# A change to a kernel

A Trainium2 kernel in raw Bass. Each change is traced through the code before it is run; then its result is given, and at the end why.

## The inputs

From the reference program:

~~~python
D_MODEL = 1024
BATCH = 1
SEQ = 512
DEPTH = 2
BLOCK = 128
A_WIDTH = D_MODEL // 2
A_HEAD_DIM = 64
A_HEADS = A_WIDTH // A_HEAD_DIM
A_KV_HEADS = A_HEADS // 4
WINDOW = 128
B_WIDTH = D_MODEL - A_WIDTH
SSM_GROUP = 16
SSM_GROUPS = B_WIDTH // SSM_GROUP
SSM_STATE = 64
DT_MIN = 0.001
DT_MAX = 0.1
C_WIDTH = D_MODEL
C_HEADS = A_HEADS
C_HEAD_DIM = C_WIDTH // C_HEADS
C_KV_HEADS = C_HEADS // 4
IDX_HEADS = 8
IDX_DIM = 64
TOPK_MAX = 256
NUM_BUCKETS = 32
REL_MAX_DIST = 1024
EPS = 1e-6
NEG_INF = -1e30
EVEN_SPLITS = (A_WIDTH, A_KV_HEADS * A_HEAD_DIM, A_KV_HEADS * A_HEAD_DIM, A_WIDTH, B_WIDTH, B_WIDTH)
ODD_SPLITS = (C_WIDTH, C_KV_HEADS * C_HEAD_DIM, C_KV_HEADS * C_HEAD_DIM, C_WIDTH,
              IDX_HEADS * IDX_DIM, IDX_DIM, IDX_HEADS)
N_EVEN = (DEPTH + 1) // 2
N_ODD = DEPTH // 2
HEAD_DIM = 64
N_HEADS_TOTAL = D_MODEL // HEAD_DIM
N_MEM_HEADS = 4
N_MIX_HEADS = N_HEADS_TOTAL - N_MEM_HEADS
D_MIX = N_MIX_HEADS * HEAD_DIM
MEM_TOKENS = 256
D_FF = 2816
def setup_inputs(seed=0):
    out = dict(first_inputs(seed))
    for name, value in second_inputs(seed + 1).items():
        if name != "x":
            out[name + "_2"] = value
    return out
def setup_inputs(seed=0):
    import zlib
    import numpy as np
    out = dict(_drawn_inputs(seed))
    spreads = {}
    factors = {'norm_g': 3.103,
     'ev_q_norm_g': 8.0,
     'ev_k_norm_g': 8.0,
     'ev_sinks': 4.864,
     'ev_ssm_log_dt': 3.827,
     'ev_ssm_a_re': 200.0,
     'ev_ssm_a_im': 3.757,
     'ev_ssm_b_re': 4.757,
     'ev_ssm_b_im': 4.728,
     'ev_ssm_c_re': 4.676,
     'ev_ssm_c_im': 4.864,
     'ev_glu_b': 8.0,
     'od_q_norm_g': 8.0,
     'od_k_norm_g': 8.0,
     'norm_mem_2': 4.65,
     'conv_b_2': 18.815,
     'norm_ffn_2': 3.645,
     'b_forget_2': 54.024}
    for name, (base, spread) in spreads.items():
        noise = np.random.default_rng([zlib.crc32(name.encode()), seed]).standard_normal(out[name].shape)
        drawn = base * np.exp(spread * noise) if base else spread * noise
        out[name] = __import__('jax').numpy.asarray(drawn.astype(out[name].dtype))
    for name, factor in factors.items():
        out[name] = (out[name] * factor).astype(out[name].dtype)
    return out
~~~

## The kernel

This version passes the check below. Parts that the changes do not touch are left out, as marked.

~~~python
import math
from contextlib import ExitStack
import numpy as np
import concourse.bass as bass
from concourse import mybir
F32 = mybir.dt.float32
F32R = mybir.dt.float32r
BF16 = mybir.dt.bfloat16
I32 = mybir.dt.int32
ALU = mybir.AluOpType
ACT = mybir.ActivationFunctionType
P = 128
S = 512
# ... lines 14 to 18 left out
BIG = 3e38
MAGIC = 12582912.0
AH, AD, AKV = 8, 64, 2
CH, CD, CKV = 8, 128, 2
IH, ID = 8, 64
TOPK = 128
G, GH, GP = 32, 16, 64
ST = G * GP // P
FH, FD = 12, 64
MH, MT = 4, 256
DFF = 2816
FC = DFF // P
NB = 32
BX = 640
C_NORM_G, C_MIX, C_MEM, C_FFN, C_GLU, C_SKIP, C_EQ, C_EK, C_OQ, C_OK = 0, 16, 32, 48, 64, 72, 76, 77, 78, 79
C_ROWS = 80
C_CONV = C_ROWS
C_MAG = C_CONV + 2 * 176
C_TURN, C_FRE, C_FIM = C_MAG + ST, C_MAG + 2 * ST, C_MAG + 3 * ST
C_COLS = C_MAG + 4 * ST
RAW, SPLIT, SLOT = 2, 3, 2048
class Signal:
    def __init__(self, ctx, nc, name):
        self.s = ctx.enter_context(nc.semaphore(name))
        self.base = 0
    def at(self, n):
        return self.base + n
    def passed(self, n):
        self.base += n
class Weights:
    def __init__(self, ctx, nc):
        self.slots = []
        self.raw = ctx.enter_context(nc.sbuf_tensor("w_raw", [P, RAW, SLOT], F32))
        self.hi = ctx.enter_context(nc.sbuf_tensor("w_hi", [P, SPLIT, SLOT], F32R))
        self.lo = ctx.enter_context(nc.sbuf_tensor("w_lo", [P, SPLIT, SLOT], F32R))
        self.loaded = [ctx.enter_context(nc.semaphore(f"w_loaded{i}")) for i in range(RAW)]
        self.hi_done = ctx.enter_context(nc.semaphore("w_hi_done"))
        self.split_done = ctx.enter_context(nc.semaphore("w_split_done"))
        self.used = ctx.enter_context(nc.semaphore("w_used"))
        self.sent = 0
        self.cut = 0
        self.arrived = [0] * RAW
        self.need = []
# ... lines 62 to 66 left out
    def load(self, sp, until):
        for n in range(self.sent, min(len(self.slots), until + RAW + SPLIT)):
            kk, nn, pieces = self.slots[n]
            if n >= RAW:
                sp.wait_ge(self.split_done, n - RAW + 1)
            dst = self.raw[:, n % RAW, 0:kk * nn].rearrange("p (k n) -> p k n", k=kk)
            for c, src in pieces:
                sp.dma_start(dst[:, :, c:c + src.shape[2]], src).then_inc(self.loaded[n % RAW], 16)
            self.sent = n + 1
    def split(self, pool, until):
        for n in range(self.cut, min(len(self.slots), until + SPLIT)):
# ... lines 78 to 80 left out
            pool.wait_ge(self.loaded[n % RAW], self.need[n])
# ... lines 82 to 85 left out
            pool.tensor_tensor(lo, raw, hi.bitcast(F32), ALU.subtract).then_inc(self.split_done, 1)
            self.cut = n + 1
    def parts(self, n):
# ... lines 89 to 91 left out
def block_kernel(nc, t, out):
    ctx = ExitStack()
    with ctx:
        sb = lambda name, shape, dt=F32: ctx.enter_context(nc.sbuf_tensor(name, shape, dt))
# ... lines 96 to 113 left out
        AW, CW, FW = AH * AD, CH * CD, FH * FD
# ... lines 115 to 136 left out
        for layer in range(2):
            w_mem_k[layer] = wide(t["w_mem_kv_2"][layer], 0, 256)
            w_mem_v[layer] = wide(t["w_mem_kv_2"][layer], 256, 256)
            w_in = (fox, dil)[layer]
            if layer == 0:
                w_forget = wide(w_in, 3 * FW, P)
            w_q[layer] = wide(w_in, 0, FW)
            w_k[layer] = wide(w_in, FW, FW)
            w_v[layer] = wide(w_in, 2 * FW, FW)
            w_qm[layer] = wide(w_in, 3 * FW + (FH if layer == 0 else 0), 256)
            w_out[layer] = deep(t["w_out_2"][layer], 0, KD)
            for part in range(2):
                first = len(W.slots)
                for i in range(part * HALF, (part + 1) * HALF):
                    up = tiles(t["w_up_2"][layer], 0, KD)
                    W.add(KD, 256, [(0, up[:, :, i * P:(i + 1) * P]), (P, up[:, :, DFF + i * P:DFF + (i + 1) * P])])
                w_up[layer, part] = first
                w_down[layer, part] = deep(t["w_down_2"][layer], part * HALF, HALF)
        h = sb("h", [P, T, D])
        x_hi = sb("x_hi", [P, KD, S], F32R)
        x_lo = sb("x_lo", [P, KD, S], F32R)
        col = sb("col", [P, C_COLS])
        ident = sb("ident", [P, P])
# ... lines 160 to 166 stand in the diff
        neg_sink = sb("neg_sink", [P, AH])
        ssm_bt = sb("ssm_bt", [P, 2, 4, P])
        ssm_ct = sb("ssm_ct", [P, 3, 4, P])
        ps = ctx.enter_context(nc.psum_tensor("ps", [P, 8, 512], F32))
        bias_rows = nc.dram_tensor("bias_rows", [2, AH, P, BX], F32, kind="Internal")
        dve_link, act_link = sig("dve_link"), sig("act_link")
        names = ("mm_done", "bank_free", "loads_in", "a_ready", "b_ready", "c_ready", "d_ready", "e_ready",
# ... lines 174 to 177 left out
        sg = {n: sig(n) for n in names}
        mm_done, bank_free, loads_in = sg["mm_done"], sg["bank_free"], sg["loads_in"]
        bias_in = (sg["bias_in"], sg["bias_in2"])
        def linker(eng, link):
            def run(ins):
                link.passed(1)
                ins.then_inc(link.s, 1)
                eng.wait_ge(link.s, link.base)
            return run
# ... lines 187 to 193 left out
        with ExitStack() as c:
            st = lambda name, shape, dt=F32: c.enter_context(nc.sbuf_tensor(name, shape, dt))
# ... lines 196 to 206 left out
            b_in = st("b_in", [P, 2, ST, GH])
# ... lines 208 to 213 left out
            zeroed, par_in, brow_ready, rows_stored = sg["a_ready"], sg["b_ready"], sg["c_ready"], sg["d_ready"]
            turned_in, par_done, dt_in, bb_ready = sg["turned"], sg["probs_ready"], sg["dt_in"], sg["e_ready"]
            a_in, c_in, rel_in, b_in_ready = sg["n_root"], sg["n_normed"], sg["n_hi"], sg["n_x"]
            bias_made = sg["n_turned"]
            n_loads = {}
            @b.sync
            def _(sp):
# ... lines 221 to 228 left out
                sp.dma_start(h[:, :, :], t["x"][0].rearrange("(t p) d -> p t d", p=P)).then_inc(loads_in.s, 16)
                W.load(sp, -SPLIT)
# ... lines 231 to 234 left out
                sp.wait_ge(loads_in.s, loads_in.at(16))
# ... lines 236 to 239 left out
            def _(act):
                def load(dst, src, arrival=par_in):
                    act.dma_start(dst, src).then_inc(arrival.s, 16)
                    n_loads[arrival] = n_loads.get(arrival, 0) + 16
                load(rel[:, :], t["rel_bias"], rel_in)
                load(bucket[:, :], t["c_bucket"], rel_in)
                load(neg_rows[:, :, :], t["c_neg_rows"], rel_in)
                load(b_in[:, 0, :, :], t["ev_ssm_b_re"][0].rearrange("(j g) p h -> (g p) j h", g=2), b_in_ready)
                load(b_in[:, 1, :, :], t["ev_ssm_b_im"][0].rearrange("(j g) p h -> (g p) j h", g=2), b_in_ready)
                load(sink_b[:, :], t["ev_sinks"].to_broadcast([P, AH]), b_in_ready)
                load(ident[:, :], t["c_ident"])
                for name, c0 in (("norm_g", C_NORM_G), ("norm_mix_2", C_MIX), ("norm_mem_2", C_MEM), ("norm_ffn_2", C_FFN)):
                    load(rows[c0:c0 + 16, :], t[name].rearrange("l (k p) -> (l k) p", p=P))
                for l in range(2):
                    load(conv_rows[:, 2 * l, :], t["conv_w_2"][l, 0:2].rearrange("j (k p) -> (j k) p", p=P))
                    load(conv_rows[0:44, 2 * l + 1, :], t["conv_w_2"][l, 2].rearrange("(k p) -> k p", p=P))
                    load(conv_rows[44:88, 2 * l + 1, :], t["conv_b_2"][l].rearrange("(k p) -> k p", p=P))
                load(rows[C_GLU:C_GLU + 8, :], t["ev_glu_b"][0].rearrange("(k p) -> k p", p=P))
                load(rows[C_SKIP:C_SKIP + 4, :], t["ev_ssm_d"][0].rearrange("(k g) h -> k (g h)", k=4))
                for c0, name in ((C_EQ, "ev_q_norm_g"), (C_EK, "ev_k_norm_g")):
                    for i in range(2):
                        load(rows[c0:c0 + 1, 64 * i:64 * i + 64], t[name])
                load(rows[C_OQ:C_OQ + 1, :], t["od_q_norm_g"])
# ... lines 263 to 269 stand in the diff
                act.wait_ge(turned_in.s, turned_in.at(1))
                act.activation(col[:, 0:C_ROWS], ps[:, 0, 0:C_ROWS], ACT.Copy).then_inc(par_done.s, 1)
                act.activation(col[:, C_CONV:C_CONV + 352], ps[:, 1, 0:352], ACT.Copy).then_inc(par_done.s, 1)
                act.wait_ge(turned_in.s, turned_in.at(3))
                for i, (part, sign) in enumerate(((0, 1.0), (0, -1.0), (1, -1.0))):
                    act.activation(ssm_ct[:, i, :, :], ps[:, 4 + part, :].rearrange("p (c n) -> p c n", c=4),
# ... lines 276 to 281 left out
            def _(pe):
                pe.wait_ge(rel_in.s, rel_in.at(n_loads[rel_in]))
                pe.matmul(ps[0:AH, 2, :], rel[:, :], bucket[:, 0:512], start=True, stop=True)
                pe.matmul(ps[0:AH, 3, 0:BX - 512], rel[:, :], bucket[:, 512:BX], start=True, stop=True).then_inc(bias_made.s, 1)
                pe.wait_ge(par_in.s, par_in.at(n_loads[par_in]))
# ... lines 287 to 306 left out
            def _(dve):
                link = linker(dve, dve_link)
# ... lines 309 to 320 left out
                ts = lambda o, a, s1, s2, op0, op1: link(dve.tensor_scalar(o, a, s1, s2, op0, op1))
# ... lines 322 to 350 left out
                tt(par[:, 1, :], r(10), r(11), ALU.subtract)
# ... lines 352 to 369 left out
                tt(r(21), r(21), r(22), ALU.subtract)
                dve.tensor_tensor(par[:, 3, :], r(21), r(17), ALU.mult).then_inc(brow_ready.s, 1)
                dve.wait_ge(par_in.s, par_in.at(n_loads[par_in]))
                dve.tensor_copy(ident_b[:, :], ident[:, :])
                dve.wait_ge(b_in_ready.s, b_in_ready.at(n_loads[b_in_ready]))
# ... lines 375 to 379 left out
                b_re, b_im = b_in[:, 0, :, :], b_in[:, 1, :, :]
                tt(bb[:, 0, :, :], fre, b_re, ALU.mult)
                tt(b_tmp[:, :, :], fim, b_im, ALU.mult)
                tt(bb[:, 0, :, :], bb[:, 0, :, :], b_tmp[:, :, :], ALU.subtract)
# ... lines 384 to 397 left out
        class Norm:
            def __init__(self, src, n_tiles, gain, hi, lo, normed, stat, dram=None):
                self.dram = dram
                self.src, self.n_tiles, self.gain, self.hi, self.lo = src, n_tiles, gain, hi, lo
                self.normed, self.stat, self.n = normed, stat, n_tiles * P
                self.root_ready, self.normed_ready, self.hi_ready = sg["n_root"], sg["n_normed"], sg["n_hi"]
                self.turned, self.x_ready = sg["n_turned"], sg["n_x"]
                self.arrived = (sg["n_in0"], sg["n_in1"])
# ... lines 406 to 409 left out
            def scalar(self, act):
                link, n = linker(act, act_link), self.n
                for i in range(self.n_tiles):
                    if self.dram is not None:
# ... lines 414 to 422 left out
            def vector(self, dve):
                link, n, stat = linker(dve, dve_link), self.n, self.stat
# ... lines 425 to 429 left out
                for k in range(KD):
                    dve.wait_ge(self.hi_ready.s, self.hi_ready.at(k + 1))
                    dve.scalar_tensor_tensor(self.lo[:, k, 0:n], ps[:, k, 0:n], col[:, self.gain + k:self.gain + k + 1],
                                             self.hi[:, k, 0:n].bitcast(F32), ALU.mult, ALU.subtract).then_inc(self.x_ready.s, 1)
# ... lines 434 to 444 left out
            def passed(self):
                if self.dram is not None:
                    for s_ in self.arrived:
                        s_.passed(16)
                for s_, k in ((self.root_ready, self.n_tiles), (self.normed_ready, self.n_tiles), (self.hi_ready, KD),
                              (self.turned, KD), (self.x_ready, KD)):
                    s_.passed(k)
        W.at_use = 0
        def project(jobs, norm, n, side=None):
            xs = (norm.hi, norm.lo)
            NBANK = 6 if side else 8
# ... lines 456 to 468 left out
            with ExitStack() as c:
                b = c.enter_context(stage())
                @b.sync
                def _(sp):
                    norm.sync(sp)
                    if side:
                        side.sync(sp)
                    W.load(sp, last)
# ... lines 477 to 480 left out
                def _(dve):
                    norm.vector(dve)
                    if side:
                        side.vector(dve)
                @b.tensor
                def _(pe):
                    norm.tensor(pe)
                    for m, (slot, j, kind, tile, _, _, cols) in enumerate(plan):
                        if m == 0 or plan[m - 1][0] != slot:
                            pe.wait_ge(W.split_done, slot + 1)
                        if side:
                            side.tensor(pe, m)
                        if m >= NBANK:
                            pe.wait_ge(bank_free.s, bank_free.at(m - NBANK + 1))
                        hi, lo = W.parts(slot)
# ... lines 496 to 507 left out
                def _(act):
                    norm.scalar(act)
                    for m, (slot, j, kind, tile, evacuate, i, cols) in enumerate(plan):
# ... lines 511 to 517 left out
                            evacuate(act, tile, i, ps[:, m % NBANK, 0:cols]).then_inc(bank_free.s, 1)
                        if side:
                            side.scalar(act, m)
            norm.passed()
            if side:
                side.passed()
            mm_done.passed(told[-1])
# ... lines 525 to 540 stand in the diff
                        act.wait_ge(self.summed.s, self.summed.at(m - 1))
                    act.wait_ge(bank_free.s, bank_free.at(m + 1))
                    act.activation(self.sq[:, m % 2, :], self.parts[m][0], ACT.Square).then_inc(self.squared.s, 1)
                if m == self.n + 3:
                    act.wait_ge(self.summed.s, self.summed.at(self.n))
                    act.activation(self.inv[0:self.rows, :], ps[0:self.rows, 6, :], ACT.Sqrt,
                                   bias=eps_col[0:self.rows, 0:1]).then_inc(self.root_ready.s, 1)
            def tensor(self, pe, m):
                i = m - 3
                if 0 <= i < self.n:
                    pe.wait_ge(self.squared.s, self.squared.at(i + 1))
                    c0 = 20 - self.per * i
                    pe.matmul(ps[0:self.rows, 6, :], head_sum[:, 0 if self.d_head == 64 else 1, c0:c0 + self.rows],
                              self.sq[:, i % 2, :], start=i == 0, stop=i == self.n - 1).then_inc(self.summed.s, 1)
                i = m - self.n - 6
# ... lines 556 to 563 stand in the diff
                              start=True, stop=True).then_inc(self.spread.s, 1)
            def vector(self, dve):
                dve.wait_ge(self.root_ready.s, self.root_ready.at(1))
                dve.reciprocal(self.inv[0:self.rows, :], self.inv[0:self.rows, :]).then_inc(self.inv_ready.s, 1)
                for i, (x, gain) in enumerate(self.parts):
                    dve.wait_ge(self.spread.s, self.spread.at(i + 1))
# ... lines 570 to 589 stand in the diff
                    act.wait_ge(bank_free.s, bank_free.at(1))
                    link(act.activation(fa[:, :], self.fz[:, :], ACT.Abs))
                    link(act.activation(fa[:, :], fa[:, :], ACT.Exp, scale=-1.0))
                    act.activation(fa[:, :], fa[:, :], ACT.Ln, bias=1.0).then_inc(self.soft_ready.s, 1)
# ... lines 594 to 607 stand in the diff
                self.tiles, self.cos, self.sin, self.swap, self.tmp, self.mask = tiles_, cos, sin, swap, tmp, mask
                self.rope_in, self.swapped, self.used = sg["b_ready"], sg["h_spread"], sg["h_used"]
            def sync(self, sp):
                for dst, src in ((self.cos, "c_rope_cos"), (self.sin, "c_rope_sin"), (self.swap, "c_rope_swap"),
                                 (self.mask, "c_dilated")):
                    sp.dma_start(dst[:, :], t[src]).then_inc(self.rope_in.s, 16)
# ... lines 614 to 624 left out
            def vector(self, dve):
                link = linker(dve, dve_link)
                dve.wait_ge(self.rope_in.s, self.rope_in.at(64))
                for i, x in enumerate(self.tiles):
                    dve.wait_ge(self.swapped.s, self.swapped.at(i + 1))
                    dve.tensor_tensor(self.tmp[:, i % 2, :], ps[:, 6 + i % 2, :], self.sin[:, :], ALU.mult).then_inc(self.used.s, 1)
                    link(dve.tensor_tensor(x, x, self.cos[:, :], ALU.mult))
                    link(dve.tensor_tensor(x, x, self.tmp[:, i % 2, :], ALU.add))
            def passed(self):
                self.rope_in.passed(64)
                self.swapped.passed(len(self.tiles))
                self.used.passed(len(self.tiles))
        def attention(heads, keys, scale, finish, sinks=None, bias_of=None, add=None, adds=lambda qb: True,
                      n_pair=2, bias_load=None):
            nh = len(heads)
            units = [(hd, qb) for hd in range(nh) for qb in range(T)]
            AHEAD, LEAD, NL = 3, 2, 4
            with ExitStack() as c:
                st = lambda name, shape, dt=F32: c.enter_context(nc.sbuf_tensor(nc.get_next_instruction_name() + name, shape, dt))
# ... lines 644 to 647 left out
                scores_done, logits_ready, probs_ready, probs_scaled = (sg[x] for x in ("scores_done", "logits_ready", "probs_ready", "probs_scaled"))
                turned, turned_copied, pv_done, out_free = (sg[x] for x in ("turned", "turned_copied", "pv_done", "out_free"))
                @b.sync
                def _(sp):
                    W.load(sp, W.at_use - 1)
                    if bias_load:
                        for hd in range(nh):
                            if hd >= 2:
                                sp.wait_ge(logits_ready.s, logits_ready.at(T * (hd - 1)))
                            bias_load(sp, hd)
# ... lines 658 to 664 left out
                def _(pe):
                    def scores(u):
                        hd, qb = units[u]
                        q, k, _ = heads[hd]
# ... lines 669 to 672 left out
                        more = add is not None and adds(qb)
                        mm = pe.matmul(o, q[:, qb * P:(qb + 1) * P], k[:, k0 * P:k1 * P], start=True, stop=not more)
                        if more:
                            mm = add(pe, hd, qb, o)
                        mm.then_inc(scores_done.s, 1)
                    def turn(u):
                        hd, qb = units[u]
# ... lines 680 to 686 left out
                    def values(hd):
                        pe.wait_ge(turned_copied.s, turned_copied.at(T * (hd + 1)))
                        pair = hd // n_pair
                        if pair >= 2 and hd % n_pair == 0:
                            pe.wait_ge(out_free.s, out_free.at(pair - 1))
                        _, _, v = heads[hd]
                        d = v(0).shape[1]
                        p0 = d * (hd % n_pair)
                        kt = max(keys(qb)[1] for qb in range(T))
                        for kb in range(kt):
                            qs = [qb for qb in range(T) if keys(qb)[0] <= kb < keys(qb)[1]]
                            a, z = qs[0] * P, (qs[-1] + 1) * P
                            mm = pe.matmul(ps[p0:p0 + d, 6 + pair % 2, a:z], v(kb), PT[:, hd % 2, kb, a:z],
# ... lines 700 to 711 left out
                def _(dve):
                    link = linker(dve, dve_link)
                    def logits(u):
                        hd, qb = units[u]
# ... lines 716 to 718 left out
                        if bias_load and qb == 0:
                            arrived = bias_in[hd % 2]
                            dve.wait_ge(arrived.s, arrived.at(16 * (hd // 2 + 1)))
# ... lines 722 to 726 left out
                    def scaled(u):
                        hd, qb = units[u]
# ... lines 729 to 745 left out
                def _(act):
                    def probs(u):
                        hd, qb = units[u]
                        act.wait_ge(logits_ready.s, logits_ready.at(u + 1))
                        w = width(qb)
                        if sinks is not None:
                            act.activation(stat[:, u % NL, 3:4], sinks[:, hd:hd + 1], ACT.Exp, scale=-1.0,
# ... lines 753 to 755 left out
                    def copy(u):
                        hd, qb = units[u]
                        if hd >= 2 and qb == 0:
                            act.wait_ge(pv_done.s, pv_done.at(hd - 1))
                        act.wait_ge(turned.s, turned.at(u + 1))
                        k0, k1 = keys(qb)
                        act.activation(PT[:, hd % 2, k0:k1, qb * P:(qb + 1) * P],
# ... lines 763 to 771 left out
            for s_, k in ((scores_done, n), (logits_ready, n), (probs_ready, n), (probs_scaled, n), (turned, n),
                          (turned_copied, n), (pv_done, nh), (out_free, nh // n_pair)):
                s_.passed(k)
            if bias_load:
                for s_ in bias_in:
                    s_.passed(16 * (nh // 2))
        def out_view(pair):
            return ps[:, 6 + pair % 2, :]
        def split_out(pair0, gate=None, n_pair=2):
            def finish(dve, pair, link):
                pv_done, out_free = sg["pv_done"], sg["out_free"]
                dve.wait_ge(pv_done.s, pv_done.at(n_pair * (pair + 1)))
                hi, lo, o = x_hi[:, pair0 + pair, :], x_lo[:, pair0 + pair, :], out_view(pair)
                if gate is None:
                    link(dve.tensor_copy(hi, o))
                    dve.tensor_tensor(lo, o, hi.bitcast(F32), ALU.subtract).then_inc(out_free.s, 1)
                else:
# ... lines 789 to 791 left out
                    dve.tensor_tensor(lo, g, hi.bitcast(F32), ALU.subtract).then_inc(out_free.s, 1)
            return finish
        def add_to_h(first, xs, k_tiles):
            groups = [(k, min(4, k_tiles - k)) for k in range(0, k_tiles, 4)]
            with ExitStack() as c:
# ... lines 797 to 799 left out
                def _(sp):
                    W.load(sp, last)
# ... lines 802 to 805 left out
                def _(pe):
                    for half in range(2):
                        for i, (k0, kk) in enumerate(groups):
                            slot = first + half * len(groups) + i
                            pe.wait_ge(W.split_done, slot + 1)
                            hi, lo = W.parts(slot)
# ... lines 812 to 830 left out
            mm_done.passed(6)
# ... lines 832 to 842 left out
        with ExitStack() as c:
            st = lambda name, shape, dt=F32: c.enter_context(nc.sbuf_tensor(name, shape, dt))
# ... lines 845 to 850 left out
            v = sa("ev_v", [P, T, 2 * AD])
            window = sa("window_bias", [P, AH, 2 * P])
            with ExitStack() as c2:
                s2 = lambda name, shape: c2.enter_context(nc.sbuf_tensor(name, shape, F32))
                sel64 = s2("ev_sel64", [12, 6 * P])
                def load(sp):
# ... lines 857 to 863 stand in the diff
                         (w_ev_rest, 512, "turned", silu_to(lambda i: gate_a[:, i, :])),
                         (w_ev_rest + 2, 512, "turned", copy_to(lambda i: u[:, i, :])),
                         (w_ev_rest + 4, 512, "turned", silu_to(lambda i: gate_b[:, i, :]))],
                        Norm(h, T, C_NORM_G, x_hi, x_lo, as_rows(qkg), norm_stat), S, side)
            with ExitStack() as c2:
                heads = []
# ... lines 870 to 874 left out
                attention(heads, lambda qb: (max(qb - 1, 0), qb + 1), AD ** -0.5, split_out(0, gate_a), sinks=neg_sink,
                          bias_of=lambda hd, qb, w: window[:, hd, 2 * P - w:2 * P])
            attention_memory.close()
            with ExitStack() as c2:
                s2 = lambda name, shape, dt=F32: c2.enter_context(nc.sbuf_tensor(name, shape, dt))
                time = s2("time", [P, S])
                wrk = s2("phase", [P, 2, S])
                cs = s2("cos_sin", [P, 2, 2, S])
                vb = s2("v_parts", [P, 4, S])
                z = s2("z", [P, 2, 2, S])
                pr = s2("products", [P, 2, 4, S])
                b = c2.enter_context(stage())
                time_in, turns_ready, table_ready, z_ready, pr_ready = (sg[x] for x in ("b_ready", "a_ready", "c_ready", "d_ready", "e_ready"))
                bu_done, bu_free, y_ready, gelu_done = sg["scores_done"], sg["logits_ready"], sg["pv_done"], sg["out_free"]
                pr_used = sg["turned"]
                @b.sync
                def _(sp):
                    sp.dma_start(time[:, :], t["c_time"]).then_inc(time_in.s, 16)
                    W.load(sp, W.at_use - 1)
# ... lines 894 to 903 left out
                def _(act):
                    link = linker(act, act_link)
# ... lines 906 to 940 left out
                def _(dve):
                    link = linker(dve, dve_link)
                    def turns(j):
# ... lines 944 to 949 left out
                        dve.scalar_tensor_tensor(w, time[:, :], r, w, ALU.mult, ALU.subtract).then_inc(turns_ready.s, 1)
# ... lines 951 to 953 left out
                    for j in range(ST):
# ... lines 955 to 957 left out
                        cos, sin = cs[:, j % 2, 0, :], cs[:, j % 2, 1, :]
                        dve.tensor_tensor(vb[:, 0, :], re, cos, ALU.mult)
                        dve.tensor_tensor(vb[:, 1, :], im, sin, ALU.mult)
                        dve.tensor_tensor(vb[:, 2, :], im, cos, ALU.mult)
                        dve.tensor_tensor(vb[:, 3, :], re, sin, ALU.mult).then_inc(bu_free.s, 1)
                        dve.wait_ge(bu_free.s, bu_free.at(j + 1))
                        dve.tensor_tensor(vb[:, 0, :], vb[:, 0, :], vb[:, 1, :], ALU.add)
                        link(dve.tensor_tensor(vb[:, 2, :], vb[:, 2, :], vb[:, 3, :], ALU.subtract))
# ... lines 966 to 978 left out
                    for k in range(4):
                        dve.wait_ge(gelu_done.s, gelu_done.at(k + 1))
                        link(dve.tensor_copy(x_hi[:, 4 + k, :], u[:, k, :]))
                        dve.tensor_tensor(x_lo[:, 4 + k, :], u[:, k, :], x_hi[:, 4 + k, :].bitcast(F32), ALU.subtract)
            for s_, n in ((time_in, 16), (turns_ready, ST), (table_ready, ST), (z_ready, 2 * ST), (pr_ready, 4 * ST),
                          (bu_done, ST), (bu_free, ST), (y_ready, 4), (gelu_done, 4), (pr_used, ST)):
                s_.passed(n)
            with ExitStack() as c2:
# ... lines 987 to 989 left out
                glu_ready = sg["a_ready"]
                @b.sync
                def _(sp):
                    W.load(sp, w_glu + 1)
# ... lines 994 to 997 left out
                def _(pe):
                    for half in range(2):
                        pe.wait_ge(W.split_done, w_glu + half + 1)
                        hi, lo = W.parts(w_glu + half)
# ... lines 1002 to 1017 left out
                def _(dve):
                    link = linker(dve, dve_link)
                    dve.wait_ge(W.used, w_glu + 2)
                    for i in range(4):
# ... lines 1022 to 1025 left out
                        dve.tensor_tensor(x_lo[:, 4 + i, :], val[:, i, :], x_hi[:, 4 + i, :].bitcast(F32), ALU.subtract)
            mm_done.passed(6)
            glu_ready.passed(8)
            W.at_use = w_glu + 2
        add_to_h(w_ev_out, xs, KD)
        with ExitStack() as c:
            st = lambda name, shape, dt=F32: c.enter_context(nc.sbuf_tensor(name, shape, dt))
            qk = st("od_qk", [P, 10, S])
            v = st("od_v", [P, T, 2 * CD])
            gate = st("od_gate", [P, 8, S])
            unseen = st("unseen", [P, T, S], BF16)
            with ExitStack() as c2:
                s2 = lambda name, shape, dt=F32: c2.enter_context(nc.sbuf_tensor(name, shape, dt))
# ... lines 1039 to 1044 stand in the diff
                         (w_od_gate, CW, "turned", silu_to(lambda i: gate[:, i, :])),
                         (w_od_qi, IH * ID, "turned", copy_to(lambda i: qi[:, i, :])),
# ... lines 1047 to 1053 stand in the diff
                b = c2.enter_context(stage())
                dots_done, seen_ready, seen_used = sg["scores_done"], sg["a_ready"], sg["b_ready"]
                index_units = [(qb, i) for qb in range(1, T) for i in range(IH)]
                @b.sync
                def _(sp):
                    W.load(sp, W.at_use - 1)
# ... lines 1060 to 1085 left out
                def _(dve):
                    link = linker(dve, dve_link)
# ... lines 1088 to 1101 left out
            mm_done.passed(1)
            for s_ in (dots_done, seen_ready, seen_used):
                s_.passed(n)
            with ExitStack() as c2:
# ... lines 1106 to 1108 left out
                def load_bias(sp, hd):
                    sp.dma_start(far[:, hd % 2, :], bass.AP(bias_rows, hd * P * BX + 127, [[BX - 1, P], [1, S]])).then_inc(bias_in[hd % 2].s, 16)
                def add_unseen(pe, hd, qb, o):
                    return pe.matmul(o, ident_b[:, :], unseen[:, qb, 0:(qb + 1) * P], start=False, stop=True)
                attention(heads, causal_keys, CD ** -0.5, split_out(0, gate, 1),
                          bias_of=lambda hd, qb, w: by_x(far[:, hd % 2, :], qb, w), add=add_unseen, adds=lambda qb: qb > 0,
                          n_pair=1, bias_load=load_bias)
        add_to_h(w_od_out, xs, KD)
        for layer in range(2):
            with ExitStack() as c:
                st = lambda name, shape, dt=F32: c.enter_context(nc.sbuf_tensor(f"{name}{layer}", shape, dt))
                km = st("km", [P, 2, MT])
                vm = st("vm", [P, 2, MH * FD])
                with ExitStack() as c2:
                    mem = c2.enter_context(nc.sbuf_tensor(f"mem{layer}", [P, 2, D], F32))
                    m_hi = c2.enter_context(nc.sbuf_tensor(f"m_hi{layer}", [P, KD, MT], F32R))
                    m_lo = c2.enter_context(nc.sbuf_tensor(f"m_lo{layer}", [P, KD, MT], F32R))
                    project([(w_mem_k[layer], 256, "turned", copy_to(lambda i: km[:, i, :])),
                             (w_mem_v[layer], 256, "tokens", tokens_to(vm))],
                            Norm(mem, 2, C_MEM + 8 * layer, m_hi, m_lo, mem, norm_stat, t["mem_2"][0]), MT)
                qk = st("qk", [P, 12, S])
# ... lines 1130 to 1137 stand in the diff
                        (w_qm[layer], 256, "turned", copy_to(lambda i: qm[:, i, :]))]
# ... lines 1139 to 1145 stand in the diff
                                    s2("rope_swap", [P, P]), s2("rope_tmp", [P, 2, S]), mask)
                    project(jobs, Norm(h, T, C_MIX + 8 * layer, x_hi, x_lo, as_rows(qk), norm_stat), S, side)
                def head_list(q_, k_, v_, n, d=FD):
                    return [(q_[64 * (i % 2):64 * (i % 2) + 64, i // 2, :], k_[64 * (i % 2):64 * (i % 2) + 64, i // 2, :],
# ... lines 1150 to 1156 stand in the diff
                    attention(head_list(q, k, v, FH), causal_keys, FD ** -0.5, split_out(0),
                              bias_of=lambda hd, qb, w: by_x(mask, qb, w))
                attention(head_list(qm, km, vm, MH), lambda qb: (0, 2), FD ** -0.5, split_out(6),
                          bias_of=lambda hd, qb, w: causal[:, 0:w])
            add_to_h(w_out[layer], xs, KD)
            with ExitStack() as c:
                st = lambda name, shape, dt=F32: c.enter_context(nc.sbuf_tensor(f"{name}{layer}", shape, dt))
                a_hi, a_lo = st("a_hi", [P, HALF, S], F32R), st("a_lo", [P, HALF, S], F32R)
                cv = st("cv", [P, 4, 2, S])
                norm = Norm(h, T, C_FFN + 8 * layer, x_hi, x_lo, cv[:, :, :, :].rearrange("p b v s -> p b (v s)"), norm_stat)
                base_ready, conv_done, silu_done, joined = sg["a_ready"], sg["b_ready"], sg["c_ready"], sg["d_ready"]
                banks_read, added = sg["bank_free"], sg["added"]
                units = [(part, i) for part in range(2) for i in range(HALF)]
                groups = [(k, min(4, HALF - k)) for k in range(0, HALF, 4)]
                tap = lambda j, half, u: col[:, C_CONV + 176 * layer + 44 * j + FC * half + u:][:, 0:1]
                up_slot = lambda u: w_up[layer, u // HALF] + u % HALF
# ... lines 1173 to 1176 left out
                def _(sp):
                    W.load(sp, w_down[layer, 1] + 2 * len(groups) - 1)
                @b.gpsimd
                def _(pool):
                    W.split(pool, w_down[layer, 1] + 2 * len(groups))
                @b.tensor
                def _(pe):
                    norm.tensor(pe)
                    for part in range(2):
                        for i in range(HALF):
                            u = part * HALF + i
                            pe.wait_ge(W.split_done, up_slot(u) + 1)
                            hi, lo = W.parts(up_slot(u))
# ... lines 1190 to 1200 left out
                        for half in range(2):
                            pe.wait_ge(banks_read.s, banks_read.at(HALF * part + (9 if half == 0 else HALF)))
                            for g, (k0, kk) in enumerate(groups):
                                slot = w_down[layer, part] + half * len(groups) + g
                                pe.wait_ge(W.split_done, slot + 1)
                                pe.wait_ge(joined.s, joined.at(HALF * part + k0 + kk))
                                hi, lo = W.parts(slot)
# ... lines 1208 to 1236 left out
                def _(dve):
                    norm.vector(dve)
                    link = linker(dve, dve_link)
# ... lines 1240 to 1251 left out
                    def join(u):
                        part, i = units[u]
                        dve.wait_ge(silu_done.s, silu_done.at(u + 1))
                        if u == HALF:
                            dve.wait_ge(W.used, w_down[layer, 0] + 2 * len(groups))
# ... lines 1257 to 1259 left out
                        dve.tensor_tensor(a_lo[:, i, :], a, a_hi[:, i, :].bitcast(F32), ALU.subtract).then_inc(joined.s, 1)
                    for part in range(2):
# ... lines 1262 to 1266 left out
                        for half in range(2):
                            for tile in range(T):
                                if tile < T - 1:
                                    dve.wait_ge(mm_done.s, mm_done.at(6 * part + 3 * half + tile + 1))
                                else:
                                    dve.wait_ge(W.used, w_down[layer, part] + (half + 1) * len(groups))
                                hv = h[:, tile, half * 512:half * 512 + 512]
                                dve.tensor_tensor(hv, hv, ps[:, down_bank(half, tile), :], ALU.add).then_inc(added.s, 1)
                norm.passed()
                n = len(units)
                for s_, k_ in ((banks_read, n), (base_ready, 2 * n), (conv_done, n), (silu_done, n), (joined, n),
                               (added, 16), (mm_done, 12)):
                    s_.passed(k_)
                W.at_use = w_down[layer, 1] + 2 * len(groups)
        with ExitStack() as c:
            st = lambda name, shape, dt=F32: c.enter_context(nc.sbuf_tensor(name, shape, dt))
# ... lines 1283 to 1286 left out
            gain_in, root_ready, res_ready, stored = sg["b_ready"], sg["a_ready"], sg["c_ready"], sg["stored"]
# ... lines 1288 to 1295 left out
            def _(act):
                link = linker(act, act_link)
# ... lines 1298 to 1301 left out
            def _(dve):
                link = linker(dve, dve_link)
# ... lines 1304 to 1309 left out
def constants():
    f = np.float32
    p, x = np.arange(P)[:, None], np.arange(S)[None, :]
    dist = p - x + 384
    causal = np.where(dist >= 0, f(0), f(NEG)).astype(f)
    n = np.maximum(511 - np.arange(BX), 0)
    nf = np.maximum(n, 1).astype(f)
    large = NB // 2 + (np.log(nf / f(NB // 2)) / f(math.log(1024 / (NB // 2))) * f(NB - NB // 2)).astype(np.int32)
    bucket_of = np.where(n < NB // 2, n, np.minimum(large, NB - 1))
    bucket = (bucket_of[None, :] == np.arange(NB)[:, None]).astype(f)
    d = 511 - np.arange(BX)
    neg = np.zeros((AH, 2, BX), f)
    neg[:, 0, :] = np.where(d < 0, f(NEG), f(0))
    neg[:, 1, :] = np.where((d < 0) | (d >= P), f(NEG), f(0))
    count = (dist >= 0) * ((dist <= 128).astype(int) + (dist % 4 == 0) + (dist % 16 == 0))
    dilated = np.where(count > 0, np.log(np.maximum(count, 1)) * math.sqrt(FD), NEG).astype(f)
    head_sum = np.zeros((P, 2, 40), f)
    head_sum[:64, 0, 20] = head_sum[64:, 0, 21] = 1 / 64
    head_sum[:, 1, 20] = 1 / 128
    sel64 = np.zeros((12, 6 * P), f)
    sel128 = np.zeros((12, 12 * P), f)
# ... lines 1331 to 1336 stand in the diff
    swap = np.zeros((P, P), f)
    for m in range(P):
# ... lines 1339 to 1345 stand in the diff
    from concourse.bass_utils import run_bass_kernel_spmd
    nc = bacc.Bacc("TRN2", target_bir_lowering=False, num_devices=1)
    arrays = {name: np.ascontiguousarray(a) for name, a in inputs.items()}
    arrays.update(constants())
    views = {name: nc.dram_tensor(name, a.shape, mybir.dt.from_np(a.dtype), kind="ExternalInput").ap()
             for name, a in arrays.items()}
# ... lines 1352 to 1355 left out
~~~

## The check

Each version is built for the chip and then run in the instruction-level simulator with its race detector on. The run must end, and the outputs must be finite and agree with the reference within bounds. A version can fail by a data race, a semaphore race, a deadlock, NaN or inf, wrong values, a read of memory that it has not written, or a refusal by the build. The simulator fills memory that was never written with NaN and refuses most reads of bytes that still belong to an earlier tile.

## Change 1, to the kernel above

~~~diff
--- before.py
+++ after.py
@@ -160,7 +160,6 @@
         ident_b = sb("ident_b", [P, P], BF16)
         causal = sb("causal", [P, S])
         head_sum = sb("head_sum", [P, 2, 40])
-        sel128 = sb("sel128", [12, 12 * P])
         eps_col = sb("eps_col", [P, 1])
         pih_col = sb("pih_col", [P, 1])
         norm_stat = sb("norm_stat", [P, 3 * T])
@@ -263,7 +262,6 @@
                 load(rows[C_OK:C_OK + 1, :], t["od_k_norm_g"])
                 load(causal[:, :], t["c_causal"])
                 load(head_sum[:, :, :], t["c_head_sum"])
-                load(sel128[:, :], t["c_sel128"])
                 act.wait_ge(dt_in.s, dt_in.at(1))
                 act.activation(R[:, 12, :], R[:, 11, :], ACT.Sin, scale=6.283185).then_inc(dt_in.s, 1)
                 act.activation(R[:, 13, :], R[:, 11, :], ACT.Sin, scale=3.1415925).then_inc(dt_in.s, 1)
@@ -525,16 +523,15 @@
             bank_free.passed(len(plan))
             W.at_use = last + 1
         class HeadNorm:
-            def __init__(self, parts, d_head, sq, inv, sel=None, load=None):
+            def __init__(self, parts, d_head, sq, inv, sel, load, n_loads):
                 self.parts, self.d_head, self.sq, self.inv = parts, d_head, sq, inv
-                self.sel, self.load = sel128 if sel is None else sel, load
+                self.sel, self.load, self.loaded = sel, load, 16 * n_loads
                 self.n, self.per = len(parts), P // d_head
                 self.rows = self.n * self.per
                 self.squared, self.summed, self.root_ready = sg["h_squared"], sg["h_summed"], sg["h_root"]
                 self.inv_ready, self.spread, self.used = sg["h_inv"], sg["h_spread"], sg["h_used"]
             def sync(self, sp):
-                if self.load:
-                    self.load(sp)
+                self.load(sp)
             def scalar(self, act, m):
                 if m < self.n:
                     if m >= 2:
@@ -556,8 +553,7 @@
                 if 0 <= i < self.n:
                     if i == 0:
                         pe.wait_ge(self.inv_ready.s, self.inv_ready.at(1))
-                        if self.load:
-                            pe.wait_ge(loads_in.s, loads_in.at(32))
+                        pe.wait_ge(loads_in.s, loads_in.at(self.loaded))
                     if i >= 2:
                         pe.wait_ge(self.used.s, self.used.at(i - 1))
                     pe.matmul(ps[:, 6 + i % 2, :], self.sel[0:self.rows, i * P:(i + 1) * P], self.inv[0:self.rows, :],
@@ -570,20 +566,21 @@
                     dve.scalar_tensor_tensor(x, x, col[:, gain:gain + 1], ps[:, 6 + i % 2, :],
                                              ALU.mult, ALU.mult).then_inc(self.used.s, 1)
             def passed(self):
-                if self.load:
-                    loads_in.passed(32)
+                loads_in.passed(self.loaded)
                 for s_, n in ((self.squared, self.n), (self.summed, self.n), (self.root_ready, 1), (self.inv_ready, 1),
                               (self.spread, self.n), (self.used, self.n)):
                     s_.passed(n)
         class ForgetGate:
-            def __init__(self, cum, fz, fa, b_f):
-                self.cum, self.fz, self.fa, self.b_f = cum, fz, fa, b_f
-                self.b_in, self.soft_ready = sg["b_ready"], sg["c_ready"]
+            def __init__(self, cum, sel, c32, sel32, fz, fa, b_f):
+                self.cum, self.sel, self.c32, self.sel32 = cum, sel, c32, sel32
+                self.fz, self.fa, self.b_f = fz, fa, b_f
+                self.b_in, self.sel_in, self.soft_ready = sg["b_ready"], sg["a_ready"], sg["c_ready"]
             def evacuate(self, act, i, o):
                 act.wait_ge(self.b_in.s, self.b_in.at(16))
                 return act.activation(self.fz[:, :], o[0:FH, :], ACT.Identity, bias=self.b_f[:, 0:1])
             def sync(self, sp):
                 sp.dma_start(self.b_f[:, :], t["b_forget_2"].rearrange("a h -> h a")).then_inc(self.b_in.s, 16)
+                sp.dma_start(self.sel32[:, :], t["c_sel_twice"]).then_inc(self.sel_in.s, 16)
             def scalar(self, act, m):
                 if m == 0:
                     link, fa = linker(act, act_link), self.fa
@@ -594,14 +591,21 @@
             def tensor(self, pe, m):
                 pass
             def vector(self, dve):
-                link, fz, fa, cum = linker(dve, dve_link), self.fz, self.fa, self.cum
+                link, fz, fa, cum, c32 = linker(dve, dve_link), self.fz, self.fa, self.cum, self.c32
+                dve.wait_ge(self.sel_in.s, self.sel_in.at(16))
+                dve.tensor_copy(self.sel[:, :], self.sel32[:, :])
+                link(dve.memset(c32[:, :], 0.0))
+                link(dve.tensor_copy(cum[:, :], c32[:, :]))
                 dve.wait_ge(self.soft_ready.s, self.soft_ready.at(1))
                 link(dve.scalar_tensor_tensor(fz[:, :], fz[:, :], 0.0, fa[:, :], ALU.min, ALU.subtract))
                 link(dve.memset(fa[:, :], 1.0))
-                link(dve.tensor_tensor_scan(cum[:, :], fa[:, :], fz[:, :], 0.0, ALU.mult, ALU.add))
-                dve.tensor_scalar(cum[:, :], cum[:, :], -FD ** 0.5, None, ALU.mult)
+                link(dve.tensor_tensor_scan(c32[0:FH, :], fa[:, :], fz[:, :], 0.0, ALU.mult, ALU.add))
+                link(dve.tensor_scalar(c32[0:FH, :], c32[0:FH, :], -FD ** 0.5, None, ALU.mult))
+                link(dve.tensor_copy(cum[0:FH, :], c32[0:FH, :]))
+                dve.tensor_tensor(cum[32:32 + FH, :], c32[0:FH, :], cum[0:FH, :].bitcast(F32), ALU.subtract)
             def passed(self):
                 self.b_in.passed(16)
+                self.sel_in.passed(16)
                 self.soft_ready.passed(1)
         class Rope:
             def __init__(self, tiles_, cos, sin, swap, tmp, mask):
@@ -857,7 +861,7 @@
                     sp.dma_start(sel64[:, :], t["c_sel64"]).then_inc(loads_in.s, 16)
                     sp.dma_start(window[:, :, :], bass.AP(bias_rows, AH * P * BX + 127 + 256, [[BX - 1, P], [P * BX, AH], [1, 2 * P]])).then_inc(loads_in.s, 16)
                 side = HeadNorm([(qk[:, i, :], C_EQ if i < 4 else C_EK) for i in range(6)], AD,
-                                s2("ev_squares", [P, 2, S]), s2("ev_inverse", [12, S]), sel64, load)
+                                s2("ev_squares", [P, 2, S]), s2("ev_inverse", [12, S]), sel64, load, 2)
                 project([(w_ev_q, AW, "turned", copy_to(lambda i: qk[:, i, :])),
                          (w_ev_k, 256, "turned", copy_to(lambda i: qk[:, 4 + i, :])),
                          (w_ev_v, 128, "tokens", tokens_to(v)),
@@ -1039,6 +1043,8 @@
                 qi = s2("qi", [P, 4, S])
                 ki = s2("ki", [P, 2, S])
                 wi = s2("wi", [P, T, IH])
+                sel128 = s2("sel128", [10, 10 * P])
+                load_sel = lambda sp: sp.dma_start(sel128[:, :], t["c_sel128"][0:10, 0:10 * P]).then_inc(loads_in.s, 16)
                 project([(w_od_q, CW, "turned", copy_to(lambda i: qk[:, i, :])),
                          (w_od_k, 256, "turned", copy_to(lambda i: qk[:, 8 + i, :])),
                          (w_od_v, 256, "tokens", tokens_to(v)),
@@ -1047,7 +1053,7 @@
                          (w_od_ki, 256, "turned", copy_to(lambda i: ki[:, i, :]))],
                         Norm(h, T, C_NORM_G + 8, x_hi, x_lo, as_rows(qk), norm_stat), S,
                         HeadNorm([(qk[:, i, :], C_OQ if i < 8 else C_OK) for i in range(10)], CD,
-                                 s2("od_squares", [P, 2, S]), s2("od_inverse", [12, S])))
+                                 s2("od_squares", [P, 2, S]), s2("od_inverse", [12, S]), sel128, load_sel, 1))
                 seen = s2("seen", [P, 4, S])
                 score = s2("score", [P, 2, S])
                 top = s2("top", [P, 8])
@@ -1130,8 +1136,10 @@
                 q, k = qk[:, 0:6, :], qk[:, 6:12, :]
                 v = st("v", [P, T, FH * FD])
                 qm = st("qm", [P, 2, S])
-                mask = st("dilated_mask", [P, S])
-                cum = st("cum", [FH, S])
+                if layer == 0:
+                    cum, sel_head = st("cum", [32 + FH, S], F32R), st("sel_head", [32 + FH, FH * P], F32R)
+                else:
+                    mask = st("dilated_mask", [P, S])
                 jobs = [(w_q[layer], FW, "turned", copy_to(lambda i: q[:, i, :])),
                         (w_k[layer], FW, "turned", copy_to(lambda i: k[:, i, :])),
                         (w_v[layer], FW, "tokens", tokens_to(v)),
@@ -1139,7 +1147,8 @@
                 with ExitStack() as c2:
                     s2 = lambda name, shape: c2.enter_context(nc.sbuf_tensor(f"{name}{layer}", shape, F32))
                     if layer == 0:
-                        side = ForgetGate(cum, s2("forget_logit", [FH, S]), s2("forget_soft", [FH, S]), s2("b_f", [FH, 1]))
+                        side = ForgetGate(cum, sel_head, s2("cum32", [32 + FH, S]), s2("sel_head32", [32 + FH, FH * P]),
+                                          s2("forget_logit", [FH, S]), s2("forget_soft", [FH, S]), s2("b_f", [FH, 1]))
                         jobs.insert(0, (w_forget, P, "turned", side.evacuate))
                     else:
                         side = Rope([qk[:, i, :] for i in range(12)], s2("rope_cos", [P, S]), s2("rope_sin", [P, S]),
@@ -1150,7 +1159,7 @@
                              (lambda i: lambda kb: v_[:, kb, i * d:(i + 1) * d])(i)) for i in range(n)]
                 if layer == 0:
                     def add_decay(pe, hd, qb, o):
-                        return pe.matmul(o, sel128[0:FH, hd * P:(hd + 1) * P], cum[:, 0:(qb + 1) * P], start=False, stop=True)
+                        return pe.matmul(o, sel_head[:, hd * P:(hd + 1) * P], cum[:, 0:(qb + 1) * P], start=False, stop=True)
                     attention(head_list(q, k, v, FH), causal_keys, FD ** -0.5, split_out(0),
                               bias_of=lambda hd, qb, w: by_x(causal, qb, w), add=add_decay)
                 else:
@@ -1331,6 +1340,8 @@
     for r in range(12):
         sel64[r, 64 * r:64 * r + 64] = 1
         sel128[r, P * r:P * r + P] = 1
+    sel_twice = np.zeros((32 + FH, FH * P), f)
+    sel_twice[0:FH] = sel_twice[32:32 + FH] = sel128[0:FH, 0:FH * P]
     inv = f(1) / (f(10000.0) ** (np.arange(0, 64, 2, dtype=f) / f(64)))
     ang = np.arange(S, dtype=f)[:, None] * inv[None, :]
     cos, sin = (np.tile(g(ang).astype(f).T, (4, 1)) for g in (np.cos, np.sin))
@@ -1339,7 +1350,8 @@
         swap[m + 32 if m % 64 < 32 else m - 32, m] = -1 if m % 64 < 32 else 1
     time = np.tile(np.arange(S, dtype=f)[None, :], (P, 1))
     return {"c_causal": causal, "c_bucket": bucket, "c_neg_rows": neg, "c_dilated": dilated, "c_head_sum": head_sum,
-            "c_sel64": sel64, "c_sel128": sel128, "c_rope_cos": np.ascontiguousarray(cos), "c_rope_sin": np.ascontiguousarray(sin),
+            "c_sel64": sel64, "c_sel128": sel128, "c_sel_twice": sel_twice,
+            "c_rope_cos": np.ascontiguousarray(cos), "c_rope_sin": np.ascontiguousarray(sin),
             "c_rope_swap": swap, "c_time": time, "c_ident": np.eye(P, dtype=f)}
 def kernel(**inputs):
     import concourse.bacc as bacc
~~~

### Trace

1. The hunks, in order.
- The global `sel128` allocation is removed.
- Its load on the ACT queue (`par_in`) is removed.
- `HeadNorm` takes `sel, load, n_loads`; `sync` always loads; PE waits for `loads_in.at(self.loaded)`; `passed` advances `loads_in` by the same amount.
- `ForgetGate` gains `sel`, `c32`, `sel32`, and `sel_in` = `a_ready`, with one SP DMA of `c_sel_twice`.
- `ForgetGate.vector` fills `sel`, zeroes `c32` and `cum`, scans into `c32[0:12]`, and splits the result into `cum[0:12]` and `cum[32:44]`.
- The even `HeadNorm` gets `n_loads` 2.
- The odd layer gets a local `sel128` [10, 1280], one load on `loads_in`, and `n_loads` 1.
- `cum` becomes [44, 512] F32R and `sel_head` [44, 1536] F32R in layer 0; `mask` exists only in layer 1.
- Temporaries `cum32` [44, 512] and `sel_head32` [44, 1536] are added.
- `add_decay` contracts over 44 rows.
- The constant `sel_twice` is added.

2. Does the removed load leave a wait unmet? The waits read `par_in.at(n_loads[par_in])`, and `n_loads` is counted inside `load`, so the target drops by 16 together with the increments. The `passed` call of that stage is left out. The removed line holds no wait of its own.

3. `loads_in` counts. Even layer: two DMAs, `loaded` = 32, PE waits for base + 32, `passed(32)`. Odd layer: one DMA adds 16, PE waits for base + 16 at `i == 0`, `passed(16)`. The Trainium skill, "DMA: Bandwidth & Descriptors", states that only the full 16 means the data has landed, and that two DMAs in flight on one semaphore can meet a partial wait. Here each wait asks for the full total of the stage, so increments and target agree.

4. Shapes in the odd `HeadNorm`. `n` = 10, `per` = 128 // 128 = 1, `rows` = 10. For i = 0, 5, 9 the matmul reads `sel[0:10, 0:128]`, `[640:768]`, `[1152:1280]`, all inside [10, 1280]. The source `c_sel128[0:10, 0:1280]` has ones at row r, columns 128r to 128r+127. The first read stands behind `pe.wait_ge(loads_in.s, loads_in.at(self.loaded))`. The operands are F32 `sel` against F32 `inv`.

5. Space. Removing the global `sel128` frees 1536 × 4 = 6144 bytes per partition everywhere. The odd layer adds 5120, a net drop of 1024. Layer 0 of the loop adds `sel_head` 6144, `cum32` 2048 and `sel_head32` 6144, and loses `mask` 2048 and the global 6144, a net rise of 6144 during the projection. Several allocations are left out, so the total cannot be formed.

6. Is `a_ready` free for `sel_in`? `project` and `Norm` use `mm_done`, `bank_free`, the `n_*` names and the weight semaphores in the printed lines; `ForgetGate` uses `b_ready` and `c_ready`. One DMA adds 16, DVE waits for base + 16, and `self.sel_in.passed(16)` moves the base for the later `base_ready`. Of the earlier printed users, `turns_ready`, `glu_ready` and `seen_ready` each have a `passed` call; that of the first stage's `zeroed` is left out. A single increment source meets the single wait.

7. DVE order inside `ForgetGate.vector`.
- `tensor_copy(sel, sel32)` follows the wait on `sel_in`. It carries no link, and no DVE instruction reads `sel`.
- `memset(c32)` is linked, so the copy `cum <- c32` reads zeros on all 44 partitions; that copy is linked too.
- The scan writes `c32[0:12]` after the linked copy that read it.
- The scale in place is linked, then `cum[0:12] <- c32[0:12]` is linked, then the subtraction reads both.
- The last instruction and the `sel` copy are read by PE only in the attention stage. The body of `stage()` is left out; the last DVE write carries no increment, so PE's read depends on that stage boundary.
Each same-engine read-after-write among the printed lines has a semaphore between writer and reader.

8. Are all bytes written before they are read? `sel_twice` covers all 44 rows, with zeros in rows 12 to 31, so `sel32` and then `sel_head` are fully written under their names. `cum` rows 0 to 43 are written by the zero copy; rows 12 to 31 stay 0.0. The matmul therefore adds 0 × 0 there and meets no NaN. `c32` is fully written by the memset. `mask` is named by `Rope` and by the `else` branch of the attention call, both layer 1; the memory attention uses `causal`.

9. Values of `add_decay`. For hd = 0, 5, 11 the stationary slice is columns 0:128, 640:768, 1408:1536 of 1536. Rows hd and 32 + hd hold ones, so each output row receives `cum[hd] + cum[32 + hd]`, that is hi + (c32 − hi). For qb = 0 to 3 the moving width is 128, 256, 384, 512, within one bank. Flags `start=False, stop=True` follow the score matmul with `start=True` on the same `o`. The sum reproduces the scaled cumulative gate of the earlier version.

10. Legality of the F32R operands. DVE writes F32R through `tensor_copy` and `tensor_tensor`, the forms `link(dve.tensor_copy(hi, o))` and `dve.tensor_tensor(lo, o, hi.bitcast(F32), ALU.subtract)` that fill `x_hi` and `x_lo`. The DMA lands in the F32 `sel32`, so the SP queue is asked for no cast, and the memset targets the F32 `c32`. Both matmul operands are F32R, start at partition 0, with K = 44 and M = 128. Whether an F32R matmul may join an accumulation group begun by an F32 one, and whether K = 44 is allowed for F32R, the Trainium skill does not say; the output is fp32 PSUM in both cases. This point stays open.

11. The partition shift in `dve.tensor_tensor(cum[32:32 + FH, :], c32[0:FH, :], cum[0:FH, :].bitcast(F32), ALU.subtract)`. The Trainium skill, "VectorE: DVE Perf Modes", states that the back end refuses a `tensor_tensor` whose SBUF inputs start on different partitions, and that the hang needs two inputs in different quadrants. Both inputs start at partition 0. The output starts at 32, a quadrant start, and the hold model of that page treats an output in another quadrant as a held instruction. Read bytes (rows 0 to 11) and written bytes (rows 32 to 43) are disjoint, and the earlier zero write of rows 32 to 43 is behind a link.

12. Weighing. No printed line gives a fault that is certain. Possible faults, in the order met: a build refusal for 6144 more bytes in layer 0 or for the 44-row F32R matmul, then an unordered read across the stage boundary, whose lines are left out. The riskiest new access is the matmul read of `cum` rows 12 to 43, closed by `link(dve.tensor_copy(cum[:, :], c32[:, :]))` after the linked memset. The version is expected to pass.

Verdict before the run: it passes the check (chance of passing: 77 in 100).

### Result

The version failed with a data race.

~~~text
PsumBankConflict: PSUM bank conflict (core 0): PE WRITE(ps) and the earlier PE WRITE(ps) both use PSUM bank 0, partitions 0-31, and nothing orders them: the earlier instruction is PE instruction #3017 and engine PE is only synchronized with PE instructions through #3013. PSUM collision: two Tensor Engine matmuls from different row tiles (stationary operands at SBUF partitions 64 and 0, tiling mode 64x128) write the same PSUM bank quadrant (partitions 0-127 and 0-127) without ordering. The PE array runs different row tiles of one tiling mode concurrently; on trn2 this is NRT error 1004 (PSUM_COLLISION) at 4 or more fp32 columns per matmul and silently wrong sums at 1-2 columns.
Prior Instruction I-6845 :  PE Matmult wait:S[logits_ready]>=81 out=[dt.float32@ps_set:[[4096, 128], [1, 128]]] in=[dt.float32@qk0_set+396288:[[6144, 64], [1, 128]], dt.float32@qk0_set+393216:[[6144, 64], [1, 128]]] start_tensor_calc=True stop_tensor_calc=False tile_size=(64, 128) tile_position=(64, 0) 
Current Instruction I-6846 :  PE Matmult out=[dt.float32@ps_set:[[4096, 128], [1, 128]]] in=[dt.float32r@cum0_set:[[512, 44], [1, 128]], dt.float32r@sel_head0_set+128:[[1536, 44], [1, 128]]] start_tensor_calc=False stop_tensor_calc=True tile_size=(64, 128) tile_position=(0, 0)  update:S[scores_done]++1
~~~

## Trying a fix

The message sets two TensorE writes of `ps` bank 0 against each other. The earlier, I-6845, is the score matmul of an odd head: `head_list` slices `q` and `k` at partition 64 with 64 rows, so it runs at tile position (64, 0) with tile size (64, 128). The current one, I-6846, is `add_decay`: its 44 rows from partition 0 round up to the same tile size, at position (0, 0). These are different row tiles of one tiling mode, with only queue order between them. The line that set this off is `[32 + FH, ...]`; the former 12 rows likely took a 32-row tile, another mode. A repair must give the decay matmul another mode. Two 12-row matmuls at partitions 0 and 32 would meet as different 32-row tiles; placing the low part at partition 64 makes 76 rows, which need the full 128-row tile. The other `add`, `add_unseen`, already spans 128 rows.

~~~diff
--- before.py
+++ after.py
@@ -603,5 +603,5 @@
                 link(dve.tensor_scalar(c32[0:FH, :], c32[0:FH, :], -FD ** 0.5, None, ALU.mult))
                 link(dve.tensor_copy(cum[0:FH, :], c32[0:FH, :]))
-                dve.tensor_tensor(cum[32:32 + FH, :], c32[0:FH, :], cum[0:FH, :].bitcast(F32), ALU.subtract)
+                dve.tensor_tensor(cum[64:64 + FH, :], c32[0:FH, :], cum[0:FH, :].bitcast(F32), ALU.subtract)
             def passed(self):
                 self.b_in.passed(16)
@@ -1138,5 +1138,5 @@
                 qm = st("qm", [P, 2, S])
                 if layer == 0:
-                    cum, sel_head = st("cum", [32 + FH, S], F32R), st("sel_head", [32 + FH, FH * P], F32R)
+                    cum, sel_head = st("cum", [64 + FH, S], F32R), st("sel_head", [64 + FH, FH * P], F32R)
                 else:
                     mask = st("dilated_mask", [P, S])
@@ -1148,5 +1148,5 @@
                     s2 = lambda name, shape: c2.enter_context(nc.sbuf_tensor(f"{name}{layer}", shape, F32))
                     if layer == 0:
-                        side = ForgetGate(cum, sel_head, s2("cum32", [32 + FH, S]), s2("sel_head32", [32 + FH, FH * P]),
+                        side = ForgetGate(cum, sel_head, s2("cum32", [64 + FH, S]), s2("sel_head32", [64 + FH, FH * P]),
                                           s2("forget_logit", [FH, S]), s2("forget_soft", [FH, S]), s2("b_f", [FH, 1]))
                         jobs.insert(0, (w_forget, P, "turned", side.evacuate))
@@ -1341,6 +1341,6 @@
         sel64[r, 64 * r:64 * r + 64] = 1
         sel128[r, P * r:P * r + P] = 1
-    sel_twice = np.zeros((32 + FH, FH * P), f)
-    sel_twice[0:FH] = sel_twice[32:32 + FH] = sel128[0:FH, 0:FH * P]
+    sel_twice = np.zeros((64 + FH, FH * P), f)
+    sel_twice[0:FH] = sel_twice[64:64 + FH] = sel128[0:FH, 0:FH * P]
     inv = f(1) / (f(10000.0) ** (np.arange(0, 64, 2, dtype=f) / f(64)))
     ang = np.arange(S, dtype=f)[:, None] * inv[None, :]
~~~

With 76 rows `add_decay` occupies the whole row range, so it is no longer a second row tile of the 64x128 mode beside the score matmul. Rows 12 to 63 are zero in both operands, and all 76 rows are written before use. Bytes per partition do not change, and partition 64 is a quadrant start. The risks are that the race detector also wants order between different modes, or a later fault that the first one hid; both weigh little. Chance of passing: 87 in 100.

The patched version passed the check.

The pass confirms that the 76-row `add_decay` no longer collides with the odd heads' score matmul, and that the build takes it; the patched version was not run on a chip. The patch cures the fault by moving the low part, adds no wait and keeps the whole change. The 32-row tile of the former 12 rows stays an inference, and the alternative of two 12-row matmuls was argued, not run. The try's sentence that a repair must give the decay matmul another mode is too strict: a wait on the completion of the score matmul before `add_decay` would order the two writes as well (not run).

## Why change 1 failed

The rule stands in the message and in the Trainium skill, "PSUM — Partial Sum Buffer", which agree: two TensorE writes from different row tiles of one tiling mode into one bank and quadrant collide, with error 1004 from 4 fp32 columns up. With 128 columns a chip would be harmed too (not run). Queue order does not help, because the array runs different row tiles of one mode concurrently.

Even heads were safe, since both of their matmuls start at partition 0. Before the change the odd heads had the same pair of matmuls at the same start partitions. Only a difference in tile size protected them, and the tile size of the 12-row matmul is not printed.

The trace in hindsight. Steps 9 and 10 stood on the faulty matmul and missed it. On how the two matmuls follow each other, step 9 checked only that "Flags `start=False, stop=True` follow the score matmul with `start=True` on the same `o`", which leaves out whether consecutive PE matmuls into one bank can overlap. Step 10 noted "start at partition 0, with K = 44" and asked only whether F32R allows it and may join an F32 group. Neither compared it with the row tile of the preceding matmul, although `64 * (i % 2)` in `head_list` is printed.

Step 12's "No printed line gives a fault that is certain" is therefore false. Its list of possible faults leaves the collision out, and the read of `cum` rows 12 to 43 was not the riskiest new access; the write to `o` was, so the expected pass was wrong.

The counts in steps 3 to 5 hold. Of the other suspicions, the build accepted the space and the 44-row F32R matmul; the unlinked last DVE write and the F32R matmul joining an F32 group remain in the patched version, which passes.

To carry over. When a change alters the contraction size or start partition of a matmul that writes the same PSUM bank and quadrant as another matmul near it in the queue, work out the tile size and row position of both, for odd and even heads. Two such writes in the same tiling mode but at different row positions, with no wait between them, can collide.
